# Start of the mixer phase: order of the first gate-fill evacuation, its barrier, and the sync engine's initial loads

A Trainium2 kernel in raw Bass, reviewed for correctness before it was run.

## The reference

~~~python
import jax, jax.numpy as jnp
from jax import lax
import numpy as np
D_MODEL = 1024
BATCH = 1
SEQ = 1024
DEPTH = 1
MEM_LEN = 256
RW_HEADS = 8
RW_HEAD_DIM = 64
RW_WIDTH = RW_HEADS * RW_HEAD_DIM
DECAY_LORA = 64
AAA_LORA = 64
GATE_LORA = 128
RW_COLS = 3 * RW_WIDTH + DECAY_LORA + AAA_LORA + GATE_LORA
GN_EPS = 64e-5
ML_HEADS = 4
ML_HEAD_DIM = 128
ML_WIDTH = ML_HEADS * ML_HEAD_DIM
ML_CONV = 4
ML_CHUNK = 64
ML_COLS = 4 * ML_WIDTH + 2 * ML_HEADS
ML_NORM_EPS = 1e-6
IN_COLS = RW_COLS + ML_COLS + 2 * D_MODEL
D_FF = 2816
FFN_HALF = 0.5
XA_HEADS = 4
XA_HEAD_DIM = D_MODEL // XA_HEADS
NORM_EPS = 1e-5
kernel_name = "hybrid_rwkv7_mlstm_macaron_memxattn"
def _split(z, sizes):
    idx = np.cumsum(sizes)[:-1].tolist()
    return jnp.split(z, idx, axis=-1)
def _shift(u, j):
    if j == 0:
        return u
    return jnp.pad(u[:, :-j], ((0, 0), (j, 0), (0, 0)))
def _rmsnorm(x, g):
    xf = x.astype(jnp.float32)
    r = xf * lax.rsqrt(jnp.mean(xf * xf, axis=-1, keepdims=True) + NORM_EPS)
    return (r * g.astype(jnp.float32)).astype(x.dtype)
def _swiglu(h, w_gate, w_up, w_down):
    return (jax.nn.silu(h @ w_gate) * (h @ w_up)) @ w_down
def _causal_conv(u, w, b):
    out = b
    for j in range(ML_CONV):
        out = out + w[j] * _shift(u, j)
    return out
def _rwkv7_scan(r, decay, k, v, kk, kka):
    bsz, _, nh, n = r.shape
    def step(state, xs):
        r_t, w_t, k_t, v_t, kk_t, b_t = xs
        sa = jnp.einsum('bhvk,bhk->bhv', state, -kk_t)
        state = (state * w_t[:, :, None, :] + sa[..., None] * b_t[:, :, None, :]
                 + v_t[..., None] * k_t[:, :, None, :])
        return state, jnp.einsum('bhvk,bhk->bhv', state, r_t)
    xs = tuple(jnp.moveaxis(t, 1, 0) for t in (r, decay, k, v, kk, kka))
    init = jnp.zeros((bsz, nh, n, n), jnp.float32)
    _, y = lax.scan(step, init, xs)
    return jnp.moveaxis(y, 0, 1)
def _mlstm_chunkwise(q, k, v, i_pre, f_pre):
    bsz, seq, nh, dk = q.shape
    dv = v.shape[-1]
    nc, cl = seq // ML_CHUNK, ML_CHUNK
    def chunks(t):
        t = t.astype(jnp.float32).reshape((bsz, nc, cl, nh) + t.shape[3:])
        return jnp.moveaxis(t, 3, 1)
    q = chunks(q) * (dk ** -0.5)
    k, v = chunks(k), chunks(v)
    ig = chunks(i_pre)
    b = jnp.cumsum(jax.nn.log_sigmoid(chunks(f_pre)), axis=-1)
    b_end = b[..., -1]
    log_w_end = b_end[..., None] - b + ig
    m_chunk = jnp.max(log_w_end, axis=-1)
    w_end = jnp.exp(log_w_end - m_chunk[..., None])
    c_chunk = jnp.einsum('bhcl,bhclv,bhclk->bhcvk', w_end, v, k)
    n_chunk = jnp.einsum('bhcl,bhclk->bhck', w_end, k)
    def step(carry, xs):
        c, n, m = carry
        be, mc, cc, nck = xs
        m_new = jnp.maximum(be + m, mc)
        dec = jnp.exp(be + m - m_new)
        sc = jnp.exp(mc - m_new)
        c_new = dec[..., None, None] * c + sc[..., None, None] * cc
        n_new = dec[..., None] * n + sc[..., None] * nck
        return (c_new, n_new, m_new), (c, n, m)
    init = (jnp.zeros((bsz, nh, dv, dk), jnp.float32),
            jnp.zeros((bsz, nh, dk), jnp.float32),
            jnp.zeros((bsz, nh), jnp.float32))
    xs = tuple(jnp.moveaxis(t, 2, 0) for t in (b_end, m_chunk, c_chunk, n_chunk))
    _, (c_prev, n_prev, m_prev) = lax.scan(step, init, xs)
    c_prev = jnp.moveaxis(c_prev, 0, 2)
    n_prev = jnp.moveaxis(n_prev, 0, 2)
    m_prev = jnp.moveaxis(m_prev, 0, 2)
    causal = jnp.tril(jnp.ones((cl, cl), dtype=bool))
    log_d = jnp.where(causal, b[..., :, None] - b[..., None, :] + ig[..., None, :], -jnp.inf)
    log_inter = b + m_prev[..., None]
    m_row = jnp.maximum(log_inter, jnp.max(log_d, axis=-1))
    p = jnp.exp(log_d - m_row[..., None]) * jnp.einsum('bhcsk,bhcrk->bhcsr', q, k)
    w_inter = jnp.exp(log_inter - m_row)
    num = (jnp.einsum('bhcsr,bhcrv->bhcsv', p, v)
           + w_inter[..., None] * jnp.einsum('bhcvk,bhcsk->bhcsv', c_prev, q))
    den = jnp.sum(p, axis=-1) + w_inter * jnp.einsum('bhck,bhcsk->bhcs', n_prev, q)
    h = num / jnp.maximum(jnp.abs(den), jnp.exp(-m_row))[..., None]
    return jnp.moveaxis(h, 1, 3).reshape(bsz, seq, nh, dv)
def _token_mix(h, w_in, rw_mu, rw_w0, rw_w2, rw_a0, rw_a2, rw_g2, rw_k_k, rw_k_a, rw_r_k,
               rw_gn_w, rw_gn_b, ml_conv_w, ml_conv_b, ml_i_b, ml_f_b, ml_norm,
               w_up_rw, w_up_ml, w_out):
    bsz, seq, _ = h.shape
    f32 = jnp.float32
    z = h @ w_in
    z_rw, z_ml, z_gate = _split(z, [RW_COLS, ML_COLS, 2 * D_MODEL])
    z_rw = z_rw + (_shift(z_rw, 1) - z_rw) * rw_mu
    r, k, v, w_d, a_d, g_d = _split(z_rw, [RW_WIDTH] * 3 + [DECAY_LORA, AAA_LORA, GATE_LORA])
    w_raw = (rw_w0 + jnp.tanh(w_d) @ rw_w2).astype(f32)
    decay = jnp.exp(-jnp.exp(-jax.nn.softplus(-w_raw) - 0.5))
    a = jax.nn.sigmoid((rw_a0 + a_d @ rw_a2).astype(f32))
    g = (jax.nn.sigmoid(g_d) @ rw_g2).astype(f32)
    def heads(t):
        return t.astype(f32).reshape(bsz, seq, RW_HEADS, RW_HEAD_DIM)
    kf = k.astype(f32)
    kk = heads(kf * rw_k_k)
    kk = kk / jnp.maximum(jnp.linalg.norm(kk, axis=-1, keepdims=True), 1e-12)
    k_mod = heads(kf * (1.0 + (a - 1.0) * rw_k_a))
    r_h, v_h, a_h, w_h = heads(r), heads(v), heads(a), heads(decay)
    y = _rwkv7_scan(r_h, w_h, k_mod, v_h, kk, kk * a_h)
    mu = jnp.mean(y, axis=-1, keepdims=True)
    var = jnp.mean(jnp.square(y - mu), axis=-1, keepdims=True)
    gn_w = rw_gn_w.astype(f32).reshape(RW_HEADS, RW_HEAD_DIM)
    gn_b = rw_gn_b.astype(f32).reshape(RW_HEADS, RW_HEAD_DIM)
    y = (y - mu) * lax.rsqrt(var + GN_EPS) * gn_w + gn_b
    y = y + jnp.sum(r_h * k_mod * rw_r_k, axis=-1, keepdims=True) * v_h
    y_rw = y.reshape(bsz, seq, RW_WIDTH) * g
    q2, k2, v2, o2, i_pre, f_pre = _split(z_ml, [ML_WIDTH] * 4 + [ML_HEADS] * 2)
    qk = jax.nn.silu(_causal_conv(jnp.concatenate([q2, k2], axis=-1), ml_conv_w, ml_conv_b))
    q2, k2 = _split(qk, [ML_WIDTH, ML_WIDTH])
    def mh(t):
        return t.reshape(bsz, seq, ML_HEADS, ML_HEAD_DIM)
    hm = _mlstm_chunkwise(mh(q2), mh(k2), mh(v2), i_pre + ml_i_b, f_pre + ml_f_b)
    mu = jnp.mean(hm, axis=-1, keepdims=True)
    var = jnp.mean(jnp.square(hm - mu), axis=-1, keepdims=True)
    hm = ((hm - mu) * lax.rsqrt(var + ML_NORM_EPS)).reshape(bsz, seq, ML_WIDTH)
    y_ml = hm * ml_norm.astype(f32) * jax.nn.sigmoid(o2.astype(f32))
    g_a, g_b = _split(z_gate, [D_MODEL, D_MODEL])
    dt = h.dtype
    merged = (jax.nn.sigmoid(g_a) * (y_rw.astype(dt) @ w_up_rw)
              + jax.nn.sigmoid(g_b) * (y_ml.astype(dt) @ w_up_ml))
    return merged @ w_out
def _memory_attention(hq, hm, wq, wkv, wo):
    bsz, seq, _ = hq.shape
    mlen = hm.shape[1]
    q = (hq @ wq).reshape(bsz, seq, XA_HEADS, XA_HEAD_DIM)
    k, v = _split(hm @ wkv, [D_MODEL, D_MODEL])
    k = k.reshape(bsz, mlen, XA_HEADS, XA_HEAD_DIM)
    v = v.reshape(bsz, mlen, XA_HEADS, XA_HEAD_DIM)
    s = jnp.einsum('bshd,bmhd->bhsm', q, k).astype(jnp.float32) * (XA_HEAD_DIM ** -0.5)
    p = jax.nn.softmax(s, axis=-1).astype(hq.dtype)
    o = jnp.einsum('bhsm,bmhd->bshd', p, v).reshape(bsz, seq, D_MODEL)
    return o @ wo
def setup_inputs(seed: int = 0) -> dict:
    key = jax.random.key(seed)
    ks = iter(jax.random.split(key, 64))
    d = D_MODEL
    def nrm(shape, scale):
        return jax.random.normal(next(ks), (DEPTH,) + shape, jnp.float32) * scale
    def gain(shape):
        return 1.0 + 0.05 * jax.random.normal(next(ks), (DEPTH,) + shape, jnp.float32)
    def unif(shape, lo, hi):
        return jax.random.uniform(next(ks), (DEPTH,) + shape, jnp.float32, lo, hi)
    return {
        "x": jax.random.normal(next(ks), (BATCH, SEQ, d), jnp.float32),
        "mem": jax.random.normal(next(ks), (BATCH, MEM_LEN, d), jnp.float32),
        "ffn1_norm": gain((d,)),
        "ffn1_w_gate": nrm((d, D_FF), d ** -0.5),
        "ffn1_w_up": nrm((d, D_FF), d ** -0.5),
        "ffn1_w_down": nrm((D_FF, d), D_FF ** -0.5),
        "mix_norm": gain((d,)),
        "w_in": nrm((d, IN_COLS), d ** -0.5),
        "rw_mu": unif((RW_COLS,), 0.0, 1.0),
        "rw_w0": unif((RW_WIDTH,), -4.0, 1.0),
        "rw_w2": nrm((DECAY_LORA, RW_WIDTH), 0.5 * DECAY_LORA ** -0.5),
        "rw_a0": nrm((RW_WIDTH,), 0.1),
        "rw_a2": nrm((AAA_LORA, RW_WIDTH), AAA_LORA ** -0.5),
        "rw_g2": nrm((GATE_LORA, RW_WIDTH), GATE_LORA ** -0.5),
        "rw_k_k": 0.85 + nrm((RW_WIDTH,), 0.05),
        "rw_k_a": gain((RW_WIDTH,)),
        "rw_r_k": nrm((RW_HEADS, RW_HEAD_DIM), 0.1),
        "rw_gn_w": gain((RW_WIDTH,)),
        "rw_gn_b": nrm((RW_WIDTH,), 0.01),
        "ml_conv_w": nrm((ML_CONV, 2 * ML_WIDTH), ML_CONV ** -0.5),
        "ml_conv_b": nrm((2 * ML_WIDTH,), 0.01),
        "ml_i_b": unif((ML_HEADS,), -2.0, 0.0),
        "ml_f_b": unif((ML_HEADS,), 3.0, 6.0),
        "ml_norm": gain((ML_WIDTH,)),
        "w_up_rw": nrm((RW_WIDTH, d), RW_WIDTH ** -0.5),
        "w_up_ml": nrm((ML_WIDTH, d), ML_WIDTH ** -0.5),
        "w_out": nrm((d, d), d ** -0.5),
        "xa_norm": gain((d,)),
        "mem_norm": gain((d,)),
        "xa_wq": nrm((d, d), d ** -0.5),
        "xa_wkv": nrm((d, 2 * d), d ** -0.5),
        "xa_wo": nrm((d, d), d ** -0.5),
        "ffn2_norm": gain((d,)),
        "ffn2_w_gate": nrm((d, D_FF), d ** -0.5),
        "ffn2_w_up": nrm((d, D_FF), d ** -0.5),
        "ffn2_w_down": nrm((D_FF, d), D_FF ** -0.5),
        "final_norm": 1.0 + 0.05 * jax.random.normal(next(ks), (d,), jnp.float32),
    }
def reference(x, mem, ffn1_norm, ffn1_w_gate, ffn1_w_up, ffn1_w_down, mix_norm, w_in,
              rw_mu, rw_w0, rw_w2, rw_a0, rw_a2, rw_g2, rw_k_k, rw_k_a, rw_r_k, rw_gn_w, rw_gn_b,
              ml_conv_w, ml_conv_b, ml_i_b, ml_f_b, ml_norm, w_up_rw, w_up_ml, w_out,
              xa_norm, mem_norm, xa_wq, xa_wkv, xa_wo,
              ffn2_norm, ffn2_w_gate, ffn2_w_up, ffn2_w_down, final_norm):
    for l in range(DEPTH):
        x = x + FFN_HALF * _swiglu(_rmsnorm(x, ffn1_norm[l]), ffn1_w_gate[l], ffn1_w_up[l], ffn1_w_down[l])
        x = x + _token_mix(_rmsnorm(x, mix_norm[l]), w_in[l], rw_mu[l], rw_w0[l], rw_w2[l], rw_a0[l],
                           rw_a2[l], rw_g2[l], rw_k_k[l], rw_k_a[l], rw_r_k[l], rw_gn_w[l], rw_gn_b[l],
                           ml_conv_w[l], ml_conv_b[l], ml_i_b[l], ml_f_b[l], ml_norm[l],
                           w_up_rw[l], w_up_ml[l], w_out[l])
        x = x + _memory_attention(_rmsnorm(x, xa_norm[l]), _rmsnorm(mem, mem_norm[l]),
                                  xa_wq[l], xa_wkv[l], xa_wo[l])
        x = x + FFN_HALF * _swiglu(_rmsnorm(x, ffn2_norm[l]), ffn2_w_gate[l], ffn2_w_up[l], ffn2_w_down[l])
    return _rmsnorm(x, final_norm)
_drawn_inputs = setup_inputs
def setup_inputs(seed=0):
    import zlib
    import numpy as np
    out = dict(_drawn_inputs(seed))
    spreads = {}
    factors = {'rw_w2': 5.193,
     'rw_a0': 5.178,
     'rw_k_k': 8.0,
     'rw_k_a': 4.004,
     'rw_gn_w': 4.241,
     'rw_gn_b': 8.0,
     'ml_conv_b': 8.0,
     'ml_i_b': 8.0,
     'ml_norm': 4.173,
     'xa_norm': 8.0,
     'mem_norm': 7.798,
     'ffn2_norm': 2.974}
    for name, (base, spread) in spreads.items():
        noise = np.random.default_rng([zlib.crc32(name.encode()), seed]).standard_normal(out[name].shape)
        drawn = base * np.exp(spread * noise) if base else spread * noise
        out[name] = __import__('jax').numpy.asarray(drawn.astype(out[name].dtype))
    for name, factor in factors.items():
        out[name] = (out[name] * factor).astype(out[name].dtype)
    return out
~~~

## The kernel before

This version passed the check below.

Parts that the change does not touch are left out, as marked.

~~~python
from contextlib import ExitStack, nullcontext
import numpy as np
import concourse.bass as bass
from concourse import mybir
P = 128
D = 1024
T = 1024
KD = D // P
HALF = 512
NHALF = T // HALF
MEM = 256
FF = 2816
FFC = FF // P
FF_PARTS = (8, 8, 6)
SEG = 128
NSEG = T // SEG
NH = 8
HD = 64
RC = 4
MH = 4
XH = 4
RW_UNITS = 14
ML_UNITS = 16
GATES = 2 * KD
FILLS = GATES * NHALF
FILL_AT = (5, 8, 11, 14, 16, 19, 22, 25, 28)
PLAIN = 2
HROWS = 2 * KD + 1
LEVELS = 7
SMALL = 4
DEC = SEG + 1
EPS = 1e-5
GN_EPS = 64e-5
ML_EPS = 1e-6
KAPPA = float(np.exp(-0.5)) / 2
ML_SCALE = P ** -0.5
XA_SCALE = (D // XH) ** -0.5
ALU = mybir.AluOpType
ACT = mybir.ActivationFunctionType
# ... lines 40 to 42 left out
AX_X = mybir.AxisListType.X
C_ID, C_ONES, C_HONES, C_LOW, C_UP, C_UPEQ, C_LEV = (n * P for n in range(7))
C_ADD = C_LEV + LEVELS * P
C_RST = C_ADD + P
C_SEL = C_RST + RC * DEC
C_RSC = C_SEL + MH * P
NCONST = C_RSC + 1
CONSTS = 2
VECS = [("ffn1_norm", 8), ("mix_norm", 8), ("xa_norm", 8), ("mem_norm", 8), ("ffn2_norm", 8), ("final_norm", 8),
# ... lines 52 to 54 left out
VCOL = {}
NVEC = 0
# ... lines 57 to 71 left out
L_PE, L_ACT, L_POOL = ["lora"], ["th", "ad", "tw", "ta", "gt"], ["kkr", "sq"]
F_PE = (["ss", "bonus", "aT", "vT", "bT", "kT", "A", "Mu", "am0T", "B", "W1", "E1", "Mv"]
        + [x for n in range(2, LEVELS) for x in ((f"W{n}", f"V{n - 1}", f"E{n}") if n - 1 > SMALL else (f"W{n}", f"E{n}"))]
        + ["F", f"V{LEVELS - 1}", "UQ", "Wst", "Z", "gate"])
F_ACT = (["P", "Pi", "lnn", "rinv", "atok", "vtok", "btok", "ktok", "Wc1"]
         + [x for n in range(2, LEVELS) for x in (f"Wc{n}", f"Tc{n - 1}")] + [f"Tc{LEVELS - 1}", "W1c", "Zc", "gev"])
F_DVE = (["dec", "scan", "hend", "cc", "gs", "av", "gu", "kmod", "ssc", "n1", "n2", "rin", "kk", "kka",
          "alpha", "beta", "bv", "pend", "A", "am0", "Mu", "U0", "B", "U1", "T1", "S0s", "Mv"]
         + [x for n in range(2, LEVELS) for x in ((f"U{n}", f"T{n}") if n <= SMALL else (f"U{n}",))] + ["Q", "Uf"])
F_POOL = ["rk", "rkb", "kap", "rho", "T0"] + [f"am{n}" for n in range(1, LEVELS)] + ["IU"]
B_PE = ["U", "Y", "dS", "mean", "var"]
B_ACT = ["Un", "Y0", "Y1", "lnv", "rsv"]
B_DVE = ["dS", "S", "yc", "ve", "g1", "g2", "g3", "y1"]
B_POOL = ["bvb", "ysq", "y2", "y3", "y4"]
M_PE = ["kT", "vT", "S", "den", "num", "mean", "var", "dC", "dN"]
M_ACT = ["gtok", "ktok", "E", "nm", "vtok", "D", "aden", "lnv", "rsv"]
M_DVE = ["arg", "P", "qe", "dmax", "rec0", "rec", "hm", "yc", "ve", "g1", "g2", "g3", "y1", "C", "N"]
M_POOL = ["kw", "dec", "ysq", "y2", "y3"]
XP_PE, XP_ACT, XP_DVE = ["S"], ["q", "e"], ["mx", "nmx", "r", "p"]
XO_PE, XO_ACT, XO_DVE = ["T", "O"], ["pt", "hi"], ["lo"]
ROWS_SEQ, ROWS_ACT, FINAL_SEQ = 11, 2, 52
def layer_kernel(nc, a, out):
    ctx = ExitStack()
    sems = {}
    def sem(name):
        if name not in sems:
            sems[name] = ctx.enter_context(nc.semaphore(name))
        return sems[name]
    def dram(name, shape):
        return nc.dram_tensor(name, shape, F32, kind="Internal").ap()
    x_park = dram("x_park", [P, KD, T])
    zrw_d = dram("zrw_d", [RW_UNITS, P, T])
    zml_d = dram("zml_d", [ML_UNITS, P, T])
    gates_d = dram("gates_d", [2, KD, P, T])
    gw_d = dram("gw_d", [GATES, P, 2 * KD * P])
# ... lines 107 to 142 left out
    ROW = 4 * T
# ... lines 144 to 172 left out
    AL = mix("AL", (P, 2, NH, SEG), F32R)
# ... lines 174 to 179 left out
    ynw = ysq
    zm = mix("zm", (P, ML_UNITS, SEG))
    gtok = mix("gtok", (P, MH))
    gtoks = nc.alloc_sbuf_tensor_at("gtoks", [P, NSEG * MH], F32, offset=(base + 4 * C_SEL + 31) // 32 * 32)
# ... lines 184 to 186 left out
    CN = mix("CN", (P, 2, MH, SEG))
# ... lines 188 to 212 left out
    KB = 1024
# ... lines 214 to 228 left out
    G = [nc.alloc_psum_tensor(f"G{n}", [P, NHALF, HALF], F32) for n in range(4)]
# ... lines 230 to 281 left out
    bc_in = sem("bc_in")
    zo_in = sem("zo_in")
    rows_made = sem("rows_made")
    gtoks_pe, gtoks_made = sem("gtoks_pe"), sem("gtoks_made")
# ... lines 286 to 311 left out
    ACT_STEPS = (nsq_act, nh_act, mh_act, mg_act, l_act, f_act, b_act, m_act, xp_act, xo_act)
    DVE_STEPS = (nsq_dve, nh_dve, mh_dve, rp_dve, cv_dve, mg_dve, f_dve, b_dve, m_dve, xp_dve, xo_dve)
    PE_STEPS = (l_pe, f_pe, b_pe, m_pe, xp_pe, xo_pe)
    POOL_STEPS = (l_pool, f_pool, b_pool, m_pool)
    MIX_FREE, MIX_READY, MIX_DONE = 1, 2, 3
    stream = []
    for f in (1, 2):
        if f == 2:
            stream += [(["rw_in"], PLAIN, 8, 0), (["rw_in"], RW_UNITS - PLAIN, 8, PLAIN), (["ml_in"], 2 * MH, 8, 0),
                       (["if_in"], 1, 8, 0), (["ml_in"], MH, 8, 2 * MH), (["ml_in"], MH, 8, 3 * MH), (["up"], KD, 8, 0), (["w_out"], KD, 8, 0), (["wq"], KD, 8, 0),
                       (["wkv"], 2 * KD, 8, 0), (["wo"], KD, 8, 0)]
        first = 0
        for part, c_ in enumerate(FF_PARTS):
            stream.append(([f"wg{f}", f"wu{f}"], c_, 8, first))
            stream.append(([f"wd{f}_{part}"], KD, c_, 0))
            first += c_
    def runs():
        u = 0
        for names, n, tiles, first in stream:
            yield names, n, tiles, first, u
            u += n * len(names)
    staged = {("rw_in", PLAIN): 0, ("ml_in", 2 * MH): RW_UNITS - PLAIN}
    assert RW_UNITS - PLAIN + MH == GATES
    gates_u = gates_d.rearrange("n k p t -> (n k) p t")
    block = ctx.enter_context(nc.Block())
    class Count:
        def __init__(self):
            self.unit = self.act = self.dve = self.seq = self.phase = self.a = 0
            self.norm = self.norms = self.sq = self.z = self.silu = 0
        def advance(self, unit=0, act=0, dve=0, a=0, z=0, norm=0, norms=0):
            self.unit += unit
            self.act += act
            self.dve += dve
            self.a += a
            self.z += z
            self.norm += norm
            self.norms += norms
    def barrier(eng, c):
        arrive(eng, c)
        meet(eng, c)
    def arrive(eng, c):
        c.phase += 1
        eng.drain().then_inc(phase_end, 1)
    def meet(eng, c):
        eng.wait_ge(phase_end, 3 * c.phase)
    def segment_fills(i):
        return range(FILL_AT[i], FILL_AT[i + 1])
    def loop(eng, n):
        return eng.Fori(0, n) if n > 1 else nullcontext(0)
    def pipelined(eng, iteration, ahead=None):
        if ahead:
            ahead(0)
            iteration(0, True, False)
            with eng.Fori(1, NSEG - 1) as i:
                iteration(i, True, True)
            iteration(NSEG - 1, True, True, more=False)
        else:
            iteration(0, True, False)
            with eng.Fori(1, NSEG) as i:
                iteration(i, True, True)
        iteration(NSEG, False, True)
    def bank_act(n):
        return G[n % 2]
    def bank_dve(n):
        return G[2 + n % 2]
    @block.sync
    def _(sp):
        def segment(ap, i):
            return ap.rearrange("u p t -> p u t")[:, :, bass.ds(i * SEG, SEG)]
        def decays(i):
            for n, dst in enumerate((argb, Eb, nmb)):
                src = rows_d[n][:, bass.ds(i * SEG, SEG)].partition_broadcast(P)
                sp.dma_start(dst[:], src).then_inc(bc_in, 16)
        def gate_weights(f):
            k = f % 2
            sp.dma_start(gw[:, k].rearrange("p s c -> p (s c)").bitcast(F32), gw_d[f % GATES]).then_inc(gw_in[k], 16)
        def tokens_part(q):
            rows = slice(q * HROWS // MH, (q + 1) * HROWS // MH)
            cols = slice(rows.start * HALF, rows.stop * HALF)
            sp.dma_start(hq[:, rows, :].rearrange("p n t -> p (n t)").bitcast(F32), h_d[0][:, cols]).then_inc(hq_part[q], 16)
        def tokens(h):
            sp.dma_start(hq[:].rearrange("p n t -> p (n t)").bitcast(F32), h_d[h]).then_inc(hq_in, 16)
        def fill_weights(f):
            sp.wait_ge(fill_made, f + 1)
            if f + 2 < FILLS:
                gate_weights(f + 2)
        def fill_store(f):
            sp.wait_ge(ev_made, f + 2)
            if f + 1 == GATES:
                tokens(1)
            h = f // GATES
            sp.dma_start(gates_u[f % GATES][:, h * HALF:(h + 1) * HALF], ev[:, f % 2]).then_inc(ev_out[f % 2], 16)
        def segment_io(i):
            more = i < NSEG - 1
            for f in segment_fills(i):
                fill_weights(f)
                fill_store(f)
                if f == FILL_AT[i] and more:
                    sp.wait_ge(*f_dve.at("Mu", i))
                    sp.dma_start(zs[:], segment(zrw_d, i + 1)).then_inc(zs_in, 16)
                    sp.wait_ge(*m_dve.at("qe", i))
                    sp.dma_start(zm[:, 0:3 * MH], segment(zml_d[0:3 * MH], i + 1)).then_inc(zm_in, 16)
            sp.wait_ge(*m_pool.at("y3", i))
            sp.dma_start(segment(y_d[0:RC], i), myo[:]).then_inc(ym_out, 16)
            if more:
                decays(i + 1)
                sp.dma_start(zm[:, 3 * MH:], segment(zml_d[3 * MH:], i + 1)).then_inc(zo_in, 16)
        def mixers_io():
            for k in range(2):
                sp.wait_ge(gw_out[k], (GATES // 2 + 1) * 16)
                gate_weights(k)
            sp.wait_ge(phase_end, 3 * MIX_FREE)
            sp.dma_start(zs[:], segment(zrw_d, 0)).then_inc(zs_in, 16)
            for f in range(2):
                fill_weights(f)
            sp.wait_ge(rows_out, 3 * 16)
            decays(0)
            for r in range(2):
                sp.wait_ge(z_out[r], (RW_UNITS // 2 + 2 * MH + 1) * 16)
            sp.dma_start(zm[:, 0:3 * MH], segment(zml_d[0:3 * MH], 0)).then_inc(zm_in, 16)
            sp.dma_start(zm[:, 3 * MH:], segment(zml_d[3 * MH:], 0)).then_inc(zo_in, 16)
            for f in range(FILL_AT[0]):
                if f >= 2:
                    fill_weights(f)
                fill_store(f)
            for i in range(NSEG):
                segment_io(i)
            for f in range(FILL_AT[NSEG], FILLS - 2):
                fill_weights(f)
                fill_store(f)
            sp.wait_ge(phase_end, 3 * MIX_DONE)
        for k in range(2):
            sp.sem_inc(gw_out[k], 16)
            sp.sem_inc(ev_out[k], 16)
        for names, n, tiles, first, u0 in runs():
            w, m = tiles * P, len(names)
            def load(k, name, idx, u):
                sp.wait_ge(split_made, u + (credit - 1))
                sp.dma_start(raw[:, k, 0:w], a[name][idx]).then_inc(raw_in[k], 16)
            def store_split(k, g):
                sp.wait_ge(gate_split, g * 2 + 6)
                sp.dma_start(gw_d[g], gw[:, k].rearrange("p s c -> p (s c)").bitcast(F32)).then_inc(gw_out[k], 16)
            if names == ["up"]:
                mixers_io()
            if names == ["ml_in"] and first == 3 * MH:
                sp.wait_ge(h_out, (2 * NHALF + 1) * 16)
                for u in range(n):
                    load((u0 + u) % 2, names[0], first + u, u0 + u)
                    tokens_part(u)
                continue
            if names == ["wkv"]:
                for u in range(2):
                    load((u0 + u) % 2, "wkv", u, u0 + u)
                sp.wait_ge(unit_used, u0 + credit)
                for u in range(2, n):
                    sp.dma_start(rawkv[:, u - 2, :], a["wkv"][u]).then_inc(kv_in[u - 2], 16)
                continue
            stage = staged.get((names[0], first))
            rounds = 1 if m % 2 == 0 or n == 1 else 2
            def body(i, peeled):
                for r in range(rounds):
                    for j, name in enumerate(names):
                        o = r * m + j
                        load((u0 + o) % 2, name, i * rounds + (r + first), i * (rounds * m) + (u0 + o))
                    if stage is not None:
                        g = i * rounds + (r + stage)
                        if peeled and r == 0:
                            sp.wait_ge(nrm_made, 1)
                            sp.wait_ge(store, KD * 16)
                        sp.wait_ge(gate_split, g * 2 + 2)
                        sp.dma_start(graw[:, r], a["gates_in"][g]).then_inc(graw_in[r], 16)
                        if not (peeled and r == 0):
                            store_split(1 - r, g - 1)
            if stage == 0 or names == ["up"]:
                body(0, True)
                if names == ["up"]:
                    for f in range(FILLS - 2, FILLS):
                        fill_store(f)
                with sp.Fori(1, n // rounds) as i:
                    body(i, False)
            else:
                with loop(sp, n // rounds) as i:
                    body(i, False)
            if stage:
                store_split(1, GATES - 1)
    @block.gpsimd
    def _(pool):
        pool.sem_inc(split_made, credit)
        pool.sem_inc(hi_made, credit)
        pool.sem_inc(gate_split, 4)
        for s in POOL_STEPS:
            pool.sem_inc(s.sem, s.n)
        tt = nc.gpsimd.tensor_tensor
        def copies(col):
            return con(col).unsqueeze(1).to_broadcast([P, NH, P])
        def ahead(i):
            pool.wait_ge(zs_in, i * 16 + 16)
            tt(kk[:], zs[:, 4:8, :], vbc("rw_k_k", SEG), ALU.mult).then_inc(*l_pool.sig("kkr"))
            pool.wait_ge(*l_pool.at("kkr", i))
            tt(ksq[:], kk[:], kk[:], ALU.mult).then_inc(*l_pool.sig("sq"))
        def iteration(i, front, back, more=True):
            F, B, M = f_pool, b_pool, m_pool
            j = i - 1
            def output():
                pool.wait_ge(*b_dve.at("y1", j))
                tt(Ys[:], Ys[:], vbc("rw_gn_w", SEG), ALU.mult).then_inc(*B.sig("y2"))
                pool.wait_ge(*B.at("y2", j))
                tt(Ys[:], Ys[:], bvb[:], ALU.add).then_inc(*B.sig("y3"))
                pool.wait_ge(*B.at("y3", j))
                pool.wait_ge(yr_out, i * 16)
                tt(yo[:], Ys[:], gout[:], ALU.mult).then_inc(*B.sig("y4"))
            if back:
                tt(bvb[:], bv[:], vbc("rw_gn_b", SEG), ALU.add).then_inc(*B.sig("bvb"))
            if front:
                pool.wait_ge(*f_dve.at("kmod", i))
                tt(rkb[:], zs[:, 0:4, :], kmod[:], ALU.mult).then_inc(*F.sig("rk"))
                pool.wait_ge(*F.at("rk", i))
                tt(rkb[:], rkb[:], vbc("rw_r_k", SEG), ALU.mult).then_inc(*F.sig("rkb"))
                pool.wait_ge(*f_act.at("Pi", i))
                tt(kap[:], kmod[:], Pi[:, :, 1:DEC], ALU.mult).then_inc(*F.sig("kap"))
                pool.wait_ge(*b_pe.at("Y", j))
                tt(rho[:], zs[:, 0:4, :], Pp[:, :, 1:DEC], ALU.mult).then_inc(*F.sig("rho"))
            if back:
                pool.wait_ge(*b_dve.at("yc", j))
                tt(ysq[:], Ys[:], Ys[:], ALU.mult).then_inc(*B.sig("ysq"))
            if not front:
                output()
                return
            pool.wait_ge(*m_act.at("D", i))
            pool.wait_ge(*m_pe.at("dN", i - 1))
            tt(kw[:], mktok[:], Db[:, :, SEG - 1:SEG].to_broadcast([P, MH, SEG]), ALU.mult).then_inc(*M.sig("kw"))
            pool.wait_ge(*f_dve.at("am0", i))
            tt(Tr[:], copies(C_ID), AL[:, 0].bitcast(F32), ALU.subtract).then_inc(*F.sig("T0"))
            for n in range(1, LEVELS):
                if n == 2:
                    pool.wait_ge(*F.at("T0", i))
# ... lines 548 to 565 left out
            pool.wait_ge(ym_out, i * 16 + 16)
            pool.wait_ge(zo_in, i * 16 + 16)
            tt(myo[:], hm[:], zm[:, 12:16, :], ALU.mult).then_inc(*M.sig("y3"))
        nc.gpsimd.memset(zero[:], 0.0).then_inc(zero_made, 1)
        pool.wait_ge(zero_made, 1)
# ... lines 571 to 603 left out
    def _(pe):
# ... lines 605 to 724 left out
        def iteration(i, front, back, more=True):
            F, B, M = f_pe, b_pe, m_pe
# ... lines 727 to 789 left out
            if front:
                pe.wait_ge(zm_in, i * 16 + 16)
                pe.wait_ge(*m_dve.at("ve", i - 1))
                pe.wait_ge(*m_dve.at("N", i - 1))
                turn(m0, zm[:, MH:2 * MH, :]).then_inc(*M.sig("kT"))
                gates("s4")
                pe.wait_ge(*l_act.at("ta", i))
# ... lines 797 to 800 left out
                pe.wait_ge(*m_act.at("ktok", i))
                turn(m0, zm[:, 2 * MH:3 * MH, :]).then_inc(*M.sig("vT"))
                gates("s5")
                pe.wait_ge(*f_dve.at("alpha", i))
# ... lines 805 to 827 left out
            if not front:
                arrive(pe, c)
                gates("x4")
                return
            pe.wait_ge(*m_act.at("vtok", i))
            for h in range(MH):
                last = nc.tensor.matmul(m0[:, h * SEG:(h + 1) * SEG], zm[:, MH + h, :], zm[:, h, :], start=True, stop=True)
            last.then_inc(*M.sig("S"))
            gates("s6")
# ... lines 837 to 997 left out
        c.act += 1
        arrive(pe, c)
        fill(2 * unit)
        barrier(pe, c)
        ahead(0)
        for i in range(NSEG):
            iteration(i, True, i > 0, more=i < NSEG - 1)
        iteration(NSEG, False, True)
        assert made[0] == FILLS * unit
        meet(pe, c)
        merge()
        def merged_chunk(t):
# ... lines 1010 to 1016 left out
        keys_values()
        barrier(pe, c)
        pipelined(pe, attend)
        barrier(pe, c)
        gemm(KD, "dve", hi=ahi, lo=alo)
        ffn(nt_b[:])
        norm(nt_b[:], T)
    @block.scalar
    def _(act):
# ... lines 1026 to 1102 left out
        def project_ml():
            with act.Fori(0, MH) as i:
                for r in range(2):
# ... lines 1106 to 1108 left out
                    act.wait_ge(silu_made, i * 2 + (r + 1 + 16))
                    store_z(zml_d[i * 2 + r], r, 0)
            c.advance(unit=2 * MH, act=2 * MH, z=MH)
            c.advance(unit=1, act=1)
# ... lines 1113 to 1115 left out
            for i in range(MH // 2):
                for r in range(2):
                    act.wait_ge(act_free, i * 2 + (c.act + r + 1 + credit))
                    store_z(zml_d[i * 2 + (2 * MH + r)], r, 0)
                if i == 0:
                    mlstm_rows()
            c.advance(unit=MH, act=MH, z=MH // 2)
            with act.Fori(0, MH // 2) as i:
                for r in range(2):
                    act.wait_ge(act_free, i * 2 + (c.act + r + 1 + credit))
                    activation(po[:, r, :], po[:, r, :], ACT.Sigmoid).then_inc(silu_made, 1)
                    act.wait_ge(silu_made, i * 2 + (2 * MH + r + 1 + 16))
                    store_z(zml_d[i * 2 + (3 * MH + r)], r, 0)
            c.advance(unit=MH, act=MH, z=MH // 2)
            act.wait_ge(rows_made, 1)
# ... lines 1131 to 1163 left out
        def iteration(i, front, back, more=True):
            F, B, M = f_act, b_act, m_act
# ... lines 1166 to 1343 left out
        project_ml()
        barrier(act, c)
        act.dma_start(loraw[:, 0, :], a["lora_wa"]).then_inc(x_in, 16)
        act.dma_start(loraw[:, 1, :], a["lora_g"]).then_inc(x_in, 16)
        act.wait_ge(x_in, 4 * 16)
        values_stored()
        barrier(act, c)
        pipelined(act, iteration, ahead)
        act.wait_ge(ym_out, (NSEG + 1) * 16)
        barrier(act, c)
        split_load(y_d, yhi)
        merge()
# ... lines 1356 to 1368 left out
        keys_values()
        barrier(act, c)
        pipelined(act, attend)
        barrier(act, c)
        residual("ffn2_norm", hhi)
        ffn(None, None, nms_b[:])
# ... lines 1375 to 1380 left out
    def _(dve):
# ... lines 1382 to 1521 left out
        def newton(S, names, r, v, w, i):
# ... lines 1523 to 1527 left out
            dve.wait_ge(*S.at(names[2], i))
        def empty_fill(f):
            dve.wait_ge(fill_made, f + 1)
            dve.wait_ge(ev_out[f % 2], (f // 2 + 1) * 16)
            tt(ev[:, f % 2], G[3][:, 1, :], hq[:, 2 * KD].bitcast(F32), ALU.mult).then_inc(ev_made, 1)
        def iteration(i, front, back):
            F, B, M = f_dve, b_dve, m_dve
# ... lines 1535 to 1549 left out
            def gate_half(n):
                if front and n < len(segment_fills(i)):
                    empty_fill(FILL_AT[i] + n)
            if front:
                dve.wait_ge(*l_act.at("tw", i))
# ... lines 1555 to 1571 left out
                if not back:
                    empty_fill(2)
                dve.wait_ge(*f_pe.at("ss", i))
                ts(flat(ssc[:]), g0[:, 0, :], 1e-24, None, ALU.max).then_inc(*F.sig("ssc"))
            if front:
# ... lines 1577 to 1585 left out
                if not back:
                    for f in (3, 4):
                        empty_fill(f)
            if back:
                dve.wait_ge(*b_pe.at("dS", j))
# ... lines 1591 to 1602 left out
            if not front:
                empty_fill(FILL_AT[NSEG])
                output_variance()
                output_norm()
# ... lines 1607 to 1622 left out
            dve.wait_ge(*f_pe.at("B", i))
            stt(flat(qe[:]), zm[:, 0:MH, :].rearrange("p h t -> p (h t)"), ML_SCALE, flat(Eb[:]), ALU.mult,
                ALU.mult).then_inc(*M.sig("qe"))
            gram("B", Bm, g0, C_UP)
# ... lines 1627 to 1645 left out
                    dve.wait_ge(*f_pe.at("Mv", i))
                    tt(S0s[:], St[:], Pi[:, :, 0:1].to_broadcast([P, RC, HD]), ALU.mult).then_inc(*F.sig("S0s"))
                    gram("Mv", Mv, g2, C_UPEQ)
                    if back:
                        output_norm()
                if n == 3:
                    gate_half(1)
                if n == 5:
                    dve.wait_ge(*m_pe.at("mean", i))
                    stt(flat(hm[:]), m0, -1.0 / P, flat(hm[:]), ALU.mult, ALU.add).then_inc(*M.sig("yc"))
            dve.wait_ge(*m_pe.at("var", i))
            ts(flat(mve[:]), m0, 1.0 / P, ML_EPS, ALU.mult, ALU.add).then_inc(*M.sig("ve"))
            dve.wait_ge(*f_pool.at("IU", i))
            dve.wait_ge(*f_pe.at("F", i))
            tt(flat(Qr[:]), flat(Uf[:]), flat(g1[:]), ALU.subtract).then_inc(*F.sig("Q"))
            dve.wait_ge(*f_pe.at("UQ", i))
            tt(flat(Uf[:]), flat(Ur[:]).bitcast(F32), flat(g0[:]), ALU.add).then_inc(*F.sig("Uf"))
            dve.wait_ge(*m_act.at("rsv", i))
            gate_half(2)
            newton(M, ("g1", "g2", "g3"), mrs, mve, mnw, i)
            tt(hm[:], hm[:], mrs[:], ALU.mult).then_inc(*M.sig("y1"))
            dve.wait_ge(*m_pool.at("dec", i))
            for n, (name, src) in enumerate((("C", g0[:, 1, :]), ("N", m0))):
                dve.wait_ge(*m_pe.at(f"d{name}", i))
                part = CN[:, n].rearrange("p h t -> p (h t)")
                tt(part, part, src, ALU.add).then_inc(*M.sig(name))
        def mlstm_rows():
            assert c.seq == ROWS_SEQ, c.seq
            dve.wait_ge(x_in, 2 * 16)
            step(ts(grow[:], grow[:], gbias[:, 1:2], None, ALU.add))
            step(ts(ifr[:], ifr[:], gbias[:, 0:1], None, ALU.add))
            step(ts(brow[:], grow[:], 0.0, None, ALU.min))
            dve.wait_ge(act_seq, ROWS_ACT + 3)
            step(tt(brow[:], brow[:], nrow[:], ALU.subtract))
            step(nc.vector.tensor_tensor_scan(mrow[:], brow[:], ifr[:], 0.0, ALU.add, ALU.max))
        def mlstm_decays():
            for n in range(NSEG):
                cols = slice(n * SEG, (n + 1) * SEG)
                step(nc.vector.tensor_tensor_scan(arow[:, cols], con(C_ONES, P, MH), brow[:, cols], 0.0, ALU.mult,
                                                  ALU.add))
            step(tt(grow[:], ifr[:], arow[:], ALU.subtract))
            step(tt(arow[:], arow[:], mrow[:], ALU.subtract))
            step(nc.vector.tensor_copy(erow[:, 0:SEG], arow[:, 0:SEG]))
            before = mrow[:].rearrange("p (n t) -> p n t", n=NSEG)[:, 0:NSEG - 1, SEG - 1:SEG]
            step(tt(erow[:, SEG:T].rearrange("p (n t) -> p n t", n=NSEG - 1),
                    arow[:, SEG:T].rearrange("p (n t) -> p n t", n=NSEG - 1),
                    before.to_broadcast([MH, NSEG - 1, SEG]), ALU.add))
        def split_load(hi, lo):
            for k in range(KD):
                dve.wait_ge(y_hi, k + 1)
                tt(lo[:, k, :], ysg[:, k, :], hi[:, k, :].bitcast(F32), ALU.subtract).then_inc(y_lo, 1)
        def merge():
            S = mg_dve
            with dve.Fori(0, KD // 2) as i:
                for r in range(2):
                    output_ready(i * 2 + (c.unit + r))
                    dve.wait_ge(*mg_act.at(f"s{r}", i))
                    dve.wait_ge(*S.at(f"l{r}", i - 1))
                    banks = [bank_act(c.act + n) if r else bank_dve(c.dve + n) for n in range(2)]
                    tt(mo[:, r, :], sg[:, r, 0, :], flat(banks[0][:]), ALU.mult).then_inc(*S.sig(f"p{r}"))
                    tt(sg[:, r, 1, :], sg[:, r, 1, :], flat(banks[1][:]), ALU.mult).then_inc(*S.sig(f"q{r}"))
                    dve.wait_ge(*S.at(f"q{r}", i))
                    dve.sem_inc(act_free if r else dve_free, 2)
                    tt(mo[:, r, :], mo[:, r, :], sg[:, r, 1, :], ALU.add).then_inc(*S.sig(f"mo{r}"))
                    dve.wait_ge(*mg_act.at(f"h{r}", i))
                    tt(hlo[:, i * 2 + r, :], mo[:, r, :], hhi[:, i * 2 + r, :].bitcast(F32),
                       ALU.subtract).then_inc(*S.sig(f"l{r}"))
            c.advance(unit=KD, act=KD, dve=KD)
        def attend(i, front, back):
            S, (g0, g1, g2, g3) = xp_dve, G
            j = i - 1
            if front:
                dve.wait_ge(*xp_pe.at("S", i))
                nc.vector.reduce_max(mx[:, 0:XH], flat(g0[:]).rearrange("p (h m) -> p h m", h=XH),
                                     AX_X).then_inc(*S.sig("mx"))
                dve.wait_ge(*S.at("mx", i))
                ts(mx[:, XH:2 * XH], mx[:, 0:XH], -XA_SCALE, None, ALU.mult).then_inc(*S.sig("nmx"))
                dve.wait_ge(*xp_act.at("e", i))
                nc.vector.reciprocal(mx[:, 3 * XH:4 * XH], mx[:, 2 * XH:3 * XH]).then_inc(*S.sig("r"))
                dve.wait_ge(*S.at("r", i))
                dve.wait_ge(*xo_pe.at("T", j))
                tt(px[:], sx[:], mx[:, 3 * XH:4 * XH].unsqueeze(2).to_broadcast([P, XH, MEM]),
                   ALU.mult).then_inc(*S.sig("p"))
            if back:
                dve.wait_ge(*xo_act.at("hi", j))
                cols = bass.ds(j * SEG, SEG)
                tt(alo[:, :, cols], flat(g2[:]).rearrange("p (k t) -> p k t", k=KD), ahi[:, :, cols].bitcast(F32),
                   ALU.subtract).then_inc(*xo_dve.sig("lo"))
        dve.wait_ge(vec_in, 16)
        step(ts(hw0[:], vec[:, VCOL["rw_w0"]:VCOL["rw_w0"] + 2 * RC], 0.5, None, ALU.mult))
        def x_loaded(k):
            dve.wait_ge(xc_in[k], 16)
        def x_reloaded(k):
            dve.wait_ge(xc_in[k], 2 * 16)
        split_chunks("ffn1_norm", hhi, hlo, nt_a[:], x_loaded)
        ffn("mix_norm", hhi, hlo, nt_a[:], nms_a[:])
        norm_root(T, nms_a[:], nrm[:], nt_a[:])
        dve.sem_inc(nrm_made, 1)
        dve.wait_ge(store, KD * 16)
        for r in range(2):
            step(nc.vector.memset(stg[:, r, 0:3], 0.0))
        project_rw()
        project_ml()
        project_values(1)
        mlstm_rows()
        project_values(1)
        mlstm_decays()
        dve.sem_inc(rows_made, 1)
        project_values(MH - 2)
        c.act += 1
        barrier(dve, c)
        step(nc.vector.tensor_copy(idr[:], con(C_ID)))
        for m in (Am, Bm, Mv, Mu):
            step(nc.vector.memset(m[:], 0.0))
        empty_fill(0)
        for m in (St, dec, CN):
            step(nc.vector.memset(m[:], 0.0))
        empty_fill(1)
        barrier(dve, c)
        for i in range(NSEG):
            iteration(i, True, i > 0)
        iteration(NSEG, False, True)
        arrive(dve, c)
        for f in range(FILL_AT[NSEG] + 1, FILLS):
            empty_fill(f)
        split_load(yhi, ylo)
        merge()
        residual(1.0, "xa_norm", ahi, alo, nt_b[:], x_reloaded)
        norm_root(T, nms_b[:], nrx[:], nt_b[:])
        step(nc.vector.memset(memr[:, 2, :], 0.0))
        dve.sem_inc(nr_made, 1)
        def queries(first, n):
            for k in range(first, first + n):
                output_ready(c.unit)
                tt(qT[:, k, :], flat(bank_act(c.act)[:]), nrx[:], ALU.mult).then_inc(act_free, 1)
                c.advance(unit=1, act=1)
        queries(0, 2)
        dve.wait_ge(x_in, 5 * 16)
        mem_squares()
        queries(2, 2)
        mem_norm()
        queries(4, 3)
        def key_weights(u):
            k, at = (first_kv + u) % 2, first_kv + u
            dve.wait_ge(hi_made, at + (credit + 1))
            src = raw[:, k, :] if u < 2 else rawkv[:, u - 2, :]
            tt(wlo[:, k, :], src, whi[:, k, :].bitcast(F32), ALU.subtract).then_inc(split_made, 1)
        first_kv = c.unit + 1
        key_weights(0)
        queries(7, 1)
        for u in range(1, 2 * KD):
            key_weights(u)
        c.advance(unit=2 * KD, act=KD + KD // 2)
        barrier(dve, c)
        pipelined(dve, attend)
        barrier(dve, c)
        residual(1.0, "ffn2_norm", hhi, hlo, nt_b[:])
        ffn(None, None, None, nt_b[:], nms_b[:])
        norm_root(T, nms_b[:], nrx[:], nt_b[:])
        assert c.seq == FINAL_SEQ, c.seq
        for k in range(KD):
            x_ = xT[:, k, :]
            stt(x_, x_, v1("final_norm", k), nrx[:], ALU.mult, ALU.mult).then_inc(dve_seq, 1)
    ctx.close()
def constants():
    c = np.zeros((P, NCONST), np.float32)
    p, f = np.arange(P)[:, None], np.arange(P)[None, :]
    c[:, C_ID:C_ID + P] = p == f
    c[:, C_ONES:C_ONES + P] = 1
    c[:, C_HONES:C_HONES + P] = p // HD == f // HD
    c[:, C_LOW:C_LOW + P] = f < p
    c[:, C_UP:C_UP + P] = p < f
    c[:, C_UPEQ:C_UPEQ + P] = p <= f
    for n in range(LEVELS):
        b = 1 << n
        c[:, C_LEV + n * P:C_LEV + (n + 1) * P] = (p // (2 * b) == f // (2 * b)) & (p // b % 2 == 1) & (f // b % 2 == 0)
    c[:, C_ADD:C_ADD + P] = np.where(p <= f, 0.0, -1e30)
    c[:, C_RST:C_RST + RC * DEC] = np.arange(RC * DEC) % DEC != 0
    for h in range(MH):
        c[h, C_SEL + h * P:C_SEL + (h + 1) * P] = 1
    c[:, C_RSC] = 10 * np.log(2.0)
    return c
def kernel(**inputs):
    import concourse.bacc as bacc
    from concourse.bass_utils import run_bass_kernel_spmd
    g = {k: np.asarray(v) for k, v in inputs.items()}
    def units(w):
        k, n = w.shape[0] // P, w.shape[1] // P
        return np.ascontiguousarray(w.reshape(k, P, n, P).transpose(2, 1, 0, 3).reshape(n, P, k * P))
    def cols(v):
        return v.reshape(-1, P).T
    arrays = {}
    for f in ("ffn1", "ffn2"):
        n = f[-1]
        arrays[f"wg{n}"] = units(g[f"{f}_w_gate"][0])
        arrays[f"wu{n}"] = units(g[f"{f}_w_up"][0])
        at = 0
        for part, c in enumerate(FF_PARTS):
            arrays[f"wd{n}_{part}"] = units(g[f"{f}_w_down"][0][at * P:(at + c) * P])
            at += c
    w_in = g["w_in"][0]
    rw, mlc = RW_UNITS * P, ML_UNITS * P
    arrays["rw_in"] = units(w_in[:, :rw])
    arrays["ml_in"] = units(w_in[:, rw:rw + mlc])
    wif = np.zeros((D, P), np.float32)
    wif[:, :2 * MH] = w_in[:, rw + mlc:rw + mlc + 2 * MH]
    arrays["if_in"] = units(wif)
    gates = rw + mlc + 2 * MH
    arrays["gates_in"] = units(w_in[:, gates:])
    arrays["up"] = units(np.concatenate([g["w_up_ml"][0], g["w_up_rw"][0]], axis=0))
    arrays["w_out"] = units(g["w_out"][0])
    arrays["wq"] = units(g["xa_wq"][0])
    wkv = g["xa_wkv"][0]
    values = wkv[:, D:].reshape(2, KD // 2, P, KD // 2, 2 * P).transpose(3, 0, 2, 1, 4).reshape(KD, P, KD * P)
    arrays["wkv"] = np.ascontiguousarray(np.concatenate([units(wkv[:, :D]), values], axis=0))
    arrays["wo"] = units(g["xa_wo"][0])
    arrays["lora_wa"] = np.concatenate([g["rw_w2"][0], g["rw_a2"][0]], axis=0)
    arrays["lora_g"] = np.ascontiguousarray(g["rw_g2"][0])
    arrays["x"] = np.ascontiguousarray(g["x"][0].T.reshape(KD, P, T).transpose(1, 0, 2))
    arrays["mem"] = np.ascontiguousarray(g["mem"][0].T.reshape(KD, P, MEM).transpose(1, 0, 2))
    vecs = {n: g[n] if n == "final_norm" else g[n][0] for n, _ in VECS if n in g}
    for j in range(4):
        vecs[f"conv_w{j}"] = g["ml_conv_w"][0, j]
    vecs["conv_b"] = g["ml_conv_b"][0]
    arrays["vecs"] = np.ascontiguousarray(np.concatenate([cols(vecs[n].reshape(-1)) for n, _ in VECS], axis=1))
# ... lines 1871 to 1873 left out
    aps = {n: nc.dram_tensor(f"in_{n}", v.shape, F32, kind="ExternalInput").ap() for n, v in arrays.items()}
    out = nc.dram_tensor("out", [KD, P, T], F32, kind="ExternalOutput").ap()
# ... lines 1876 to 1879 left out
~~~

## The change

The change starts the gate fills earlier at the entry to the mixers. The vector engine announces the end of its projection work, empties the first fill from PSUM, and only then waits for the other engines, so the tensor engine can begin the second fill sooner. On the sync queue, the decay rows and the first q/k/v segment are requested before the wait for the second fill. The load of the output-gate rows, which are needed only late in a segment, moves behind the first five fills.

~~~diff
--- before.py
+++ after.py
@@ -421,20 +421,19 @@
                 sp.wait_ge(gw_out[k], (GATES // 2 + 1) * 16)
                 gate_weights(k)
             sp.wait_ge(phase_end, 3 * MIX_FREE)
             sp.dma_start(zs[:], segment(zrw_d, 0)).then_inc(zs_in, 16)
-            for f in range(2):
-                fill_weights(f)
+            fill_weights(0)
             sp.wait_ge(rows_out, 3 * 16)
             decays(0)
             for r in range(2):
                 sp.wait_ge(z_out[r], (RW_UNITS // 2 + 2 * MH + 1) * 16)
             sp.dma_start(zm[:, 0:3 * MH], segment(zml_d[0:3 * MH], 0)).then_inc(zm_in, 16)
-            sp.dma_start(zm[:, 3 * MH:], segment(zml_d[3 * MH:], 0)).then_inc(zo_in, 16)
             for f in range(FILL_AT[0]):
-                if f >= 2:
+                if f:
                     fill_weights(f)
                 fill_store(f)
+            sp.dma_start(zm[:, 3 * MH:], segment(zml_d[3 * MH:], 0)).then_inc(zo_in, 16)
             for i in range(NSEG):
                 segment_io(i)
             for f in range(FILL_AT[NSEG], FILLS - 2):
                 fill_weights(f)
@@ -1752,13 +1751,14 @@
         mlstm_decays()
         dve.sem_inc(rows_made, 1)
         project_values(MH - 2)
         c.act += 1
-        barrier(dve, c)
+        arrive(dve, c)
+        empty_fill(0)
+        meet(dve, c)
         step(nc.vector.tensor_copy(idr[:], con(C_ID)))
         for m in (Am, Bm, Mv, Mu):
             step(nc.vector.memset(m[:], 0.0))
-        empty_fill(0)
         for m in (St, dec, CN):
             step(nc.vector.memset(m[:], 0.0))
         empty_fill(1)
         barrier(dve, c)
~~~

## The check

The check is the build for the chip, then a run in the instruction-level simulator with its race detector on. The run must end, and the outputs must be finite and agree with the reference within bounds. The ways it can end:

A. it passes
B. a data race: two accesses to the same memory (SBUF, PSUM or DRAM) that nothing orders, a PSUM bank conflict among them
C. a semaphore race: a wait that different increments can meet, or an increment or clear that is not ordered with a wait and can change what the wait sees
D. deadlock or hang: instructions wait on each other for ever, whether the build finds the cycle, the simulator stops, or the run times out
E. NaN or inf turns up in an output or on the way
F. wrong values: finite, but they differ from the reference by more than the check allows
G. a read of memory that was never written or still holds another tile's data, or an access out of bounds
H. the build refuses the kernel: no space, an operand or instruction that the hardware rules do not allow, or a check of the builder such as low-precision accumulation
I. the chip stops the program with an error

## The review, before the run

**Sync queue order.** `fill_weights(0)` still waits for `fill_made` 1 before it reloads `gw[:, 0]`. `fill_weights(1)` now runs in the loop through `if f:`, so each of the fills 0..4 still gets one weight request and one store. Fill 3 needs `gw[:, 1]`, whose load now follows the `rows_out`, `z_out` and `ev_made >= 2` waits. None of those needs fill 3, so there is no cycle.

**`zo_in`.** Rows 12..15 of `zm` are now requested after `fill_store(4)`, that is after `ev_made >= 6`. The vector engine runs `empty_fill(2)`, `(3)` and `(4)` early in iteration 0. The only visible reader is Pool's `y3`, which waits `zo_in, i * 16 + 16` and comes after `hm`'s `y1`, at the end of that iteration. The count is still one increment of 16 per segment, and the next load follows `m_pool.at("y3", i)`. Safe.

**`ev` and bank `G[3][:, 1]`.** `empty_fill(0)` waits `fill_made` 1 and `ev_out[0]` 16, which is the initial credit. `fill_store(f)` waits `ev_made` at `f + 2`, so that semaphore carries a credit of one. The second fill reuses the same bank and must wait for the first evacuation. `hq[:, 2 * KD]` arrives in part 3 together with rows 12..15, which the fill itself reads. The address of `ev` is not shown. If it overlaps something ACT still uses, the early write is a direct data race.

**Hang at the new place.** `arrive(dve, c)` precedes `empty_fill(0)`, so ACT can still complete phase 1. Fill 0 needs only `gw` and `hq`, both requested before the sync queue's `MIX_FREE` wait. No deadlock found.

**`phase_end`, the least trusted place.** The tensor engine does not meet phase 1. Its code is `arrive(pe, c)`, `fill(2 * unit)`, `barrier(pe, c)`. It adds one, makes fills 0 and 1, and adds one again for phase 2. The semaphore only counts, so a wait for 3 means "all three engines" only if the second PE increment cannot come before ACT's first.

Before the change, that held indirectly:
- Fill 1 needed `empty_fill(0)` to free the bank.
- `empty_fill(0)` stood after the vector engine's full `barrier(dve, c)`, so phase 1 had already reached 3 with ACT's increment included.
- PE's second arrival was therefore ordered after ACT's first.

After the change, `empty_fill(0)` stands before `meet(dve, c)`. The chain is PE arrive (1), DVE arrive (2), fill 0, `empty_fill(0)`, fill 1, PE arrive for phase 2 (3). No visible link in it needs ACT. ACT may still be in its last Sigmoid and `store_z`, or in the row work behind `rows_made`.

The value 3 can then be PE + DVE + PE. Two waits can be met this way: the vector engine's `meet` and the sync queue's `sp.wait_ge(phase_end, 3 * MIX_FREE)`. The first lets the memsets of `Am`, `St` and `CN` start, and the second lets the `zs` load start, while ACT has not finished with memory the phase is meant to free.

Two fills of matmuls probably take longer than ACT's tail. In simulated time the right increment may come first and the values may be right, but the order is only timing. A detector that checks which increments can satisfy a wait should object.

**Other points.** `c.phase` still advances once per engine at this point. No shape, dtype or index changes. The fill arithmetic is unchanged. Memset and `idr` work stays between the two barriers.

Chances: A 0.21, B 0.17, C 0.55, D 0.03, E 0.01, F 0.01, G 0.01, H 0.005, I 0.005.

Forecast: C

## The result

The version failed with a semaphore race.

~~~text
SemaphoreRace: PE (I-4114) increments semaphore 138:phase_end from 4 to 5 and is not ordered after SP (I-535)'s wait for it >= 3, which can be met by Activation (I-10926) (incremented it to 3) and also by this update: on hardware the wait may pass after either.
~~~

## The repair

A later version passed the same check. Against the failing version:

~~~diff
--- before.py
+++ after.py
@@ -991,18 +991,19 @@
         act_bank(c.act)
         pe.wait_ge(rows_made, 1)
         for n in range(NSEG):
             last = nc.tensor.matmul(bank_act(c.act)[:, 0, n * MH:(n + 1) * MH], grow[:, n * SEG:(n + 1) * SEG],
                                     cst[0:MH, C_ID:C_ID + MH], start=True, stop=True)
         last.then_inc(gtoks_pe, 1)
         c.act += 1
         arrive(pe, c)
         fill(2 * unit)
+        meet(pe, c)
         barrier(pe, c)
         ahead(0)
         for i in range(NSEG):
             iteration(i, True, i > 0, more=i < NSEG - 1)
         iteration(NSEG, False, True)
         assert made[0] == FILLS * unit
         meet(pe, c)
         merge()
         def merged_chunk(t):
~~~

## Why

**What the semaphore counts.** `arrive` adds one to `phase_end`, and `meet` waits for `3 * c.phase`. The tensor, scalar and vector engines share this one counter. A wait for 3 means "all three have ended phase 1" only if no engine can add its phase 2 increment before the slowest has added its first.

The scalar engine keeps that rule by calling `barrier(act, c)`, and the vector engine by calling `meet` before its next barrier. The tensor engine does not. Its lines are `arrive(pe, c)`, `fill(2 * unit)`, `barrier(pe, c)`: two increments with no `phase_end` wait between them.

**Why the earlier version was ordered.** There, `empty_fill(0)` stood after the vector engine's whole `barrier(dve, c)`. The second fill needs the bank that `empty_fill(0)` empties; the wait inside `fill` is left out, but one bank, `G[3][:, 1, :]`, serves every `empty_fill`. So the tensor engine's second arrival came after the vector engine had seen 3, and therefore after the scalar engine's first arrival. The order was real, but it was carried by the place of another engine's instruction.

**What the change did.** The lines `arrive(dve, c)`, `empty_fill(0)`, `meet(dve, c)` put the evacuation before the wait. This sequence is then possible:
- PE arrives: 1.
- DVE arrives: 2.
- PE makes fill 0, DVE empties it, and PE makes the second fill.
- PE arrives for phase 2: 3.

In the lines shown, nothing in this chain needs the scalar engine. SP's `sp.wait_ge(phase_end, 3 * MIX_FREE)`, with `MIX_FREE` equal to 1, can pass on PE + DVE + PE. The vector engine's `meet` is open to the same sequence, though the message names only SP.

**The message.** In the simulated run the scalar engine was the one that "incremented it to 3", so the count was made up properly. The tensor engine's update came later, "from 4 to 5". The 4 was therefore another engine's second arrival; which one is not shown. The checker objects because no order keeps the tensor engine's update from being the one that meets the wait.

**The repair.** The single line `meet(pe, c)` after `fill(2 * unit)` makes the tensor engine wait for 3 before `barrier(pe, c)` adds its second increment. At that point `c.phase` is still 1, so the wait is for phase 1. Now each engine waits for 3 before its second arrival, so the first three increments are one from each. This is a cure, since SP and DVE can no longer be released without the scalar engine. The early fills are kept, because the wait stands after both of them.

The sync queue edits (the later `fill_weights(1)`, and the moved load of `zm[:, 3 * MH:]`) are not touched by the repair, and that version passes. They have nothing to do with the fault. Nor does the repair move `empty_fill(0)` back; running it before `meet` is harmless once the tensor engine waits for itself. Moving it back behind the full barrier should also restore the order, by the reasoning above (not run with the sync edits kept).

The evidence does not settle which bytes would be hit if the wait passed early, since the memory map is left out.

## On a chip

It could do harm: if the scalar engine lagged behind both fills, SP could load `zs` and the vector engine could start its memsets while the scalar engine was still in phase 1, and memory that phase still uses could be overwritten. The overview page of the Trainium skill says that engines run in parallel and synchronise only through semaphores, so, in the lines shown, nothing but timing would prevent it. In the run shown the scalar engine came in time, and whether those buffers overlap what it still uses is not shown.

## The review in hindsight

The review was right in letter and cause. The deciding step was to read `arrive(pe, c)`, `fill(2 * unit)`, `barrier(pe, c)` as two increments without a wait, and then to ask what had held the second one back. It found the hidden order ("`empty_fill(0)` stood after the vector engine's full `barrier(dve, c)`"), saw that the change removed it, and counted "PE + DVE + PE". It named SP's `MIX_FREE` wait, which is the wait in the message, and said that the proper increment might still come first in simulated time, as it did.

Its 0.17 for a data race rested partly on a possible overlap of `ev` with scalar-engine memory. The failing run does not speak to that, but the repaired version keeps the early write and passes. No real flaw appears in the reasoning.

## What to carry to other kernels

When a barrier is split into an arrival and a later wait on a counting semaphore, check every participant: none may add its next increment before it is ordered after everyone's previous one. An engine that arrives twice without waiting may be held back only by a data dependence on another engine, so moving that other engine's instruction across its own wait can break the count. Write out which sets of increments can reach the awaited value; if one engine can appear twice, give that engine its own wait before its second increment.
